# A change to a kernel

A Trainium2 kernel in raw Bass. Each change is traced through the code before it is run; then its result is given, and at the end why.

## The inputs

From the reference program:

~~~python
D_MODEL = 1024
BATCH = 1
SEQ = 512
DEPTH = 1
CHUNK = 64
Q_BLOCK = 128
N_MEM = 256
HEAD_DIM = 64
A_HEADS = 4
A_QK_DIM = HEAD_DIM
A_V_DIM = 2 * HEAD_DIM
B_HEADS = 8
B_DIM = HEAD_DIM
B_LEFT_CHUNKS = 8
B_BAND = B_LEFT_CHUNKS + 1
REL_CLIP = 128
C_HEADS = 4
C_DIM = 128
D_FF = 2816
ROPE_THETA = 10000.0
EPS = 1e-6
NEG = -1e30
N_BRANCH = 3
A_Q = A_HEADS * 2 * A_QK_DIM
A_V = A_HEADS * A_V_DIM
B_W = B_HEADS * B_DIM
C_W = C_HEADS * C_DIM
BRANCH_W = 512
IN_COLS = 2 * A_Q + A_V + 3 * B_W + C_W
_first_inputs = first_inputs
_narrow_inputs = first_inputs
MEM_LEN = 256
NSA_HEADS = 16
NSA_KV_GROUPS = 4
NSA_HPG = NSA_HEADS // NSA_KV_GROUPS
CMP_LEN = 32
CMP_STRIDE = 16
CMP_HIDDEN = 256
SEL_BLOCK = 64
SEL_TOPK = 8
WINDOW = 512
ROPE_THETA_2 = 500000.0
ROPE_DIM = HEAD_DIM // 4
RNN_WIDTH = D_MODEL
RNN_BLOCKS = 16
RNN_BLOCK_DIM = RNN_WIDTH // RNN_BLOCKS
CONV_WIDTH = 4
RGLRU_C = 8.0
XATTN_HEADS = 4
XATTN_WIDTH = XATTN_HEADS * HEAD_DIM
D_FF_2 = 4 * D_MODEL
def setup_inputs(seed=0):
    out = dict(first_inputs(seed))
    for name, value in second_inputs(seed + 1).items():
        if name != "x":
            out[name + "_2"] = value
    return out
def setup_inputs(seed=0):
    import zlib
    import numpy as np
    out = dict(_drawn_inputs(seed))
    spreads = {}
    factors = {'mem_2': 8.0,
     'g_mix_2': 8.0,
     'w_in_2': 8.0,
     'cmp_pos_k_2': 8.0,
     'cmp_pos_v_2': 64.0,
     'w_cmp_k1_2': 8.0,
     'w_cmp_k2_2': 8.0,
     'w_cmp_v1_2': 8.0,
     'w_cmp_v2_2': 8.0,
     'conv_w_2': 64.0,
     'conv_b_2': 64.0,
     'w_rg_a_2': 64.0,
     'b_rg_a_2': 64.0,
     'w_rg_i_2': 64.0,
     'b_rg_i_2': 64.0,
     'rg_lambda_2': 64.0,
     'g_mem_2': 8.0,
     'w_mem_kv_2': 8.0,
     'w_xo_2': 8.0,
     'w_o_2': 8.0,
     'g_mlp_2': 64.0,
     'g_final_2': 8.062,
     'w_up_2': 6.456,
     'w_down_2': 5.896}
    for name, (base, spread) in spreads.items():
        noise = np.random.default_rng([zlib.crc32(name.encode()), seed]).standard_normal(out[name].shape)
        drawn = base * np.exp(spread * noise) if base else spread * noise
        out[name] = __import__('jax').numpy.asarray(drawn.astype(out[name].dtype))
    for name, factor in factors.items():
        out[name] = (out[name] * factor).astype(out[name].dtype)
    return out
~~~

## The kernel

This version passes the check below. Parts that the changes do not touch are left out, as marked.

~~~python
import math
from contextlib import ExitStack
import numpy as np
import concourse.bass as bass
from concourse import mybir
F32 = mybir.dt.float32
F32R = mybir.dt.float32r
ACT = mybir.ActivationFunctionType
ALU = mybir.AluOpType
AX = mybir.AxisListType
P = 128
T = 512
TT = T // P
D = 1024
DC = D // P
MEM = 256
# ... lines 17 to 24 left out
HD = 64
LAMBDA_INIT = 0.8 - 0.6 * math.exp(-0.3 * 0)
# ... lines 27 to 37 left out
NVEC = _at
# ... lines 39 to 82 left out
def build(nc, a, out):
    ctx = ExitStack()
    with ctx:
        sem = lambda name: ctx.enter_context(nc.semaphore(name))
# ... lines 87 to 104 left out
        xT = place("xT", [P, DC, T])
# ... lines 106 to 108 left out
        wraw = [place(f"wraw{s}", [P, 2048]) for s in range(2)]
        whi = [place(f"whi{s}", [P, 2048], F32R) for s in range(2)]
        wlo = [place(f"wlo{s}", [P, 2048], F32R) for s in range(2)]
# ... lines 112 to 124 left out
        vec = place("vec", [P, NVEC])
# ... lines 126 to 128 left out
        gs = place("gs", [P, 8])
        lamw = place("lamw", [P, 8])
# ... lines 131 to 144 left out
        def V(name, c=0, n=1):
            at, _ = VEC_COLS[name]
            return vec[:, at + c:at + c + n]
# ... lines 148 to 152 left out
        mH = [place(f"mH{m}", [P, DC, MEM], F32R) for m in range(2)]
        mL = [place(f"mL{m}", [P, DC, MEM], F32R) for m in range(2)]
# ... lines 155 to 195 left out
        kct = place("kct", [NCMP, 4, HD])
# ... lines 197 to 227 left out
        oxL = place("oxL", [P, 2, T], F32R)
        yx = place("yx", [P, DC, T])
        y2H = place("y2H", [P, DC, T], F32R, at=arena + 40960)
        y2L = place("y2L", [P, DC, T], F32R, at=arena + 57344)
        assert top[0] <= arena + 16384 + 8192 + 16384 + 8192
        ps = [ctx.enter_context(nc.psum_tensor(f"ps{b}", [P, T], F32)) for b in range(8)]
        ident_in, vec_in, cst_in, x_in = sem("ident_in"), sem("vec_in"), sem("cst_in"), sem("x_in")
        mem_in = [sem(f"mem_in{m}") for m in range(2)]
# ... lines 236 to 241 stand in the diff
        pool_cst = sem("pool_cst")
        dve_step, act_step = sem("dve_step"), sem("act_step")
        sq_ready, sq_used = sem("sq_ready"), sem("sq_used")
        stat_full, sd_ready, diag_ready, rr_full = sem("stat_full"), sem("sd_ready"), sem("diag_ready"), sem("rr_full")
        h_tmp, h_hi, h_lo = sem("h_tmp"), sem("h_hi"), sem("h_lo")
        g_hi, g_lo, g_prod = sem("g_hi"), sem("g_lo"), sem("g_prod")
        tok_sq, tok_red, tok_sd, tok_ready = sem("tok_sq"), sem("tok_red"), sem("tok_sd"), sem("tok_ready")
        turn_full, turn_free = sem("turn_full"), sem("turn_free")
# ... lines 250 to 253 left out
        stages = {}
        count = {"k": 0, "b": [0] * 8, "s0": 0}
        def stage(name, its, src, shp, banks, rel):
            stages[name] = dict(its=its, src=src, shp=shp, k0=count["k"], m0=list(count["b"]), rel=rel,
# ... lines 258 to 263 left out
        def tok_stage(name, its, w, c0, step=512, b0=0):
            src = [lambda i, h=h: rows(w)[:, 4 * h:4 * h + 4, bass.ds(i * step + c0, 512)] for h in range(2)]
            n_banks = MT if name in ("mk", "mv", "m2") else TT
            stage(name, its, src, [(4, 512)] * 2, range(b0, b0 + n_banks), [None, b0 + n_banks - 1])
            stages[name]["b0"] = b0
        def quad_stage(name, its, w, c0, step=512, off=256):
            stage(name, its, [cols_of(w, c0, step), cols_of(w, c0 + off, step)], [(8, 256)] * 2, range(4), [1, 3])
# ... lines 271 to 273 left out
        def ffn_stages(n, wg, wu, wd):
            for half, (c0, its, nk) in enumerate(((0, 6, 12), (1536, 5, 10))):
                stage(f"up{n}{half}", its, [cols_of(wg, c0, 256), cols_of(wu, c0, 256)], [(8, 256)] * 2, range(4), [1, 3])
                down_stage(f"dn{n}{half}", 4, wd, 12 * half, nk)
        W2 = a["w_in_2"][0]
        tok_stage("mk", 1, a["w_mem_kv"][0], 0, b0=2)
# ... lines 280 to 315 left out
        def f32(ap):
            return ap.bitcast(F32)
# ... lines 318 to 327 left out
        for n, tiles, chunks in (("mk", MT, 4), ("m2", 0, 2), ("aq", 4, 4), ("ak", 4, 4), ("oa", 0, 4), ("bq", 4, 4),
                                 ("bk", 4, 4), ("cq", 4, 4), ("q0", 4, 4), ("q1", 4, 4), ("kk", 4, 4)):
# ... lines 330 to 337 left out
        sp_out, spilled, spill_back = sem("sp_out"), sem("spilled"), sem("spill_back")
        cmp_in, rg_in = sem("cmp_in"), sem("rg_in")
        bias_in = [sem(f"bias_in{h}") for h in range(2)]
        z_in = [sem(f"z_in{m}") for m in range(2)]
        xt_ready, x_turned, mem_norm_ready, mem_lo, mem_turned, mem_hi, mem_sd, mem_sq = (sem(x) for x in (
            "xt_ready", "x_turned", "mem_norm_ready", "mem_lo", "mem_turned", "mem_hi", "mem_sd", "mem_sq"))
        o_hi, o_lo, ox_hi, ox_lo, out_copied, out_turned = (sem(x) for x in ("o_hi", "o_lo", "ox_hi", "ox_lo", "out_copied", "out_turned"))
        cmp_rb, cmp_h, cmp_hid, cmp_o, cmp_copied, cmp_rope, cmp_turn = (sem(x) for x in (
            "cmp_rb", "cmp_h", "cmp_hid", "cmp_o", "cmp_copied", "cmp_rope", "cmp_turn"))
        xp_ready, xc_ready, rg_full, rg_sig, rg_u = (sem(x) for x in ("xp_ready", "xc_ready", "rg_full", "rg_sig", "rg_u"))
        lam_sum, lam_exp, y_done, y1_done, y2_done, merged = (sem(x) for x in ("lam_sum", "lam_exp", "y_done", "y1_done", "y2_done", "merged"))
        xp_zero, sp_in, sp_exp, sp_ready = (sem(x) for x in ("xp_zero", "sp_in", "sp_exp", "sp_ready"))
        rg_a, rg_t, rg_m2, rg_mult = (sem(x) for x in ("rg_a", "rg_t", "rg_m2", "rg_mult"))
        silu_done, gate_done, merge_done = sem("silu_done"), sem("gate_done"), sem("merge_done")
        out_act, out_dve, r_ready, acc_zero, qz_zero, vc_done, wrg_zero = (sem(x) for x in ("out_act", "out_dve", "r_ready", "acc_zero", "qz_zero", "vc_done", "wrg_zero"))
        attn_at = {}
        atc = [0, 0, 0, 0]
        for n, its, steps, turns, maps, groups in (("A", 2, 16, 8, 2, 2), ("B", 4, 8, 8, 4, 1), ("C", 2, 8, 8, 2, 2),
                                                   ("N0", 2, 36, 36, 18, 2), ("N1", 2, 36, 36, 18, 2),
                                                   ("X", 2, 8, 8, 4, 1)):
            attn_at[n] = dict(its=its, n=steps, S0=atc[0], T0=atc[1], M0=atc[2], O0=atc[3], turns=turns, maps=maps, groups=groups)
            atc = [atc[0] + its * steps, atc[1] + its * turns, atc[2] + its * maps, atc[3] + its * groups]
        s_full, s_taken, s_masked, s_exp, s_norm = (sem(x) for x in ("s_full", "s_taken", "s_masked", "s_exp", "s_norm"))
        t_full, t_free, pv_done, o_free = (sem(x) for x in ("t_full", "t_free", "pv_done", "o_free"))
        bias_ready, pair_ready = sem("bias_ready"), sem("pair_ready")
        oa_sq, oa_sd, oa_ready = (sem(x) for x in ("oa_sq", "oa_sd", "oa_ready"))
        S_RING, T_RING, PV_RING, O_RING = 4, 2, 3, 2
        def load_tile(sp, S, i, s):
            nk, nc_ = S["shp"][s]
            dst = wraw[s][:, 0:nk * nc_].rearrange("p (c n) -> p c n", c=nk)
            sp.dma_start(dst, S["src"][s](i)).then_inc(w_raw[s], 16)
        block = ctx.enter_context(nc.Block())
        @block.sync
        def _(sp):
            def memory(m, name):
                sp.dma_start(memx[m][:, :, :], a[name][0].rearrange("(m p) d -> p m d", p=P)).then_inc(mem_in[m], 16)
            def tokens(h):
                sp.dma_start(xin[:, 2 * h:2 * h + 2, :],
# ... lines 376 to 384 stand in the diff
                sp.wait_ge(w_lo[s], stages["mv"]["k0"])
                load_tile(sp, stages["mv"], 0, s)
            sp.dma_start(cst[:, P:NCST], a["cst"][:, P:NCST]).then_inc(cst_in, 16)
            for S in stages.values():
                if S["name"] in ("mk", "mv"):
                    continue
                def body(i, S=S):
                    for s in range(2):
                        sp.wait_ge(w_lo[s], i + S["k0"])
                        load_tile(sp, S, i, s)
                loop(sp, S["its"], body)
            for n in range(2):
                for tt, scaled in ((2 + n, out_dve), (n, out_act)):
                    sp.wait_ge(scaled, n + 1)
                    sp.dma_start(out[0, tt * P:(tt + 1) * P, :], xout[:, tt, :]).then_inc(sp_out, 16)
            sp.wait_ge(sp_out, 16 * TT)
        def pool_squares(pool, j, first=False):
# ... lines 402 to 404 left out
            with pool.Fori(0, DC // 2) as i:
                for s in range(2):
                    pool.wait_ge(sq_ready, i * 2 + (8 * j + s + 1))
                    pool.wait_ge(sq_used, i * 2 + (8 * j + s + 2))
                    pool.tensor_tensor(acc[:, :], acc[:, :], sqb[s][:, :], ALU.add).then_inc(sq_used, 1)
        @block.gpsimd
        def _(pool):
# ... lines 412 to 419 left out
            for h in range(8 + 2):
                if h >= 2:
# ... lines 422 to 427 left out
                    pool.tensor_tensor(b[:, :], bias_raw[:, h % 2, :], C("mask_chunk"), ALU.add).then_inc(bias_ready, 1)
# ... lines 429 to 437 left out
            with pool.Fori(0, DC) as i:
                for s, a_ in enumerate((acc, acc_g)):
                    pool.wait_ge(sq_ready, i * 2 + (8 * NORM["final"] + s + 1))
                    pool.wait_ge(sq_used, i * 2 + (8 * NORM["final"] + s + 2))
                    pool.tensor_tensor(a_[:, :], a_[:, :], sqb[s][:, :], ALU.add).then_inc(sq_used, 1)
            pool.wait_ge(h_tmp, 8)
            pool.dma_start(spill, xT[:, :, :].rearrange("p c t -> p (c t)")).then_inc(spilled, 16)
# ... lines 445 to 466 left out
            pool.wait_ge(pv_done, PV_RING + attn_at["X"]["M0"])
            pool.wait_ge(spilled, 16)
            pool.dma_start(xT[:, :, :].rearrange("p c t -> p (c t)"), spill).then_inc(spill_back, 16)
# ... lines 470 to 474 left out
            for c in range(DC - 1):
                pool.wait_ge(sq_ready, 8 * j + c + 1)
                pool.wait_ge(sq_used, 8 * j + c + 2)
                pool.tensor_tensor(acc[:, :], acc[:, :], sqb[c % 2][:, :], ALU.add).then_inc(sq_used, 1)
        class Order:
            def __init__(self, eng, sem_):
                self.eng, self.sem, self.n, self.i, self.per = eng, sem_, 0, None, 0
            def __call__(self, ins):
                ins.then_inc(self.sem, 1)
                self.n += 1
                self.eng.wait_ge(self.sem, self.n if self.i is None else self.i * self.per + self.n)
# ... lines 486 to 504 left out
        def act_split(act, S, s, i):
            if S["name"] == LAST and isinstance(i, int) and i == S["its"] - 1:
                return
            act.wait_ge(w_raw[s], i * 16 + 16 * (S["k0"] + 2))
# ... lines 509 to 512 left out
            act.activation(whi[s][:, :], wraw[s][:, :], ACT.Copy).then_inc(w_hi[s], 1)
        def dve_split(dve, S, s, i):
            if S["name"] == LAST and isinstance(i, int) and i == S["its"] - 1:
                return
            dve.wait_ge(w_hi[s], i + (S["k0"] + 2))
            dve.tensor_tensor(wlo[s][:, :], wraw[s][:, :], f32(whi[s][:, :]), ALU.subtract).then_inc(w_lo[s], 1)
# ... lines 519 to 628 left out
        def act_attention(act, names, o_to):
            seq, lag = steps(names)
            last = len(seq) - 1
            for slot in range(len(seq) + lag - 1):
# ... lines 633 to 646 left out
                if t >= 0 and seq[t].turned:
# ... lines 648 to 659 left out
                    act.activation(dst, src, ACT.Copy).then_inc(t_free, 1)
                for te in ((t - 4, t - 3, t - 2, t - 1, t) if t == last else (t - 4,)):
# ... lines 662 to 665 left out
                    act.activation(o_to(e), e.obank[:, :], ACT.Copy).then_inc(o_free, 1)
        def dve_attention(dve, order, names, mask_of, gate_of=None):
            seq, lag = steps(names)
            last = len(seq) - 1
            for slot in range(len(seq) + 1):
                if slot <= last:
# ... lines 672 to 674 left out
                    if e.m == "c":
# ... lines 676 to 678 left out
                        dve.tensor_tensor(v, v, st[:, 32:36].unsqueeze(2).broadcast_to([P, TT, NC32]), ALU.subtract).then_inc(s_masked, 1)
# ... lines 680 to 693 left out
                if slot:
# ... lines 695 to 703 left out
                    else:
# ... lines 705 to 708 left out
                        if e.kind == "A" and e.m == 1:
                            order(dve.tensor_tensor(st[:, 16 + c:17 + c], st[:, 16 + c:17 + c], gs[:, 3:4], ALU.mult))
                            dve.scalar_tensor_tensor(s_[:, 0:n], s_[:, 0:n], st[:, 16 + c:17 + c], seq[slot - 2].Sm[:, 0:n],
                                                     ALU.mult, ALU.add).then_inc(s_norm, 1)
# ... lines 713 to 727 left out
        def pe_cols(pe, S, banks, rh, rl, ready, n=T, fresh=False, between={}):
            def body(i, chunks_outside=False):
                for s in range(2):
                    nk, nc_ = S["shp"][s]
                    pe.wait_ge(w_lo[s], i + (S["k0"] + 1))
                    def product(g, b, kc):
                        at = kc * nc_ + g * P
                        return mm3(pe, ps[b][:, 0:n], whi[s][:, at:at + P], wlo[s][:, at:at + P],
# ... lines 736 to 759 left out
                if S["its"] < 4:
                    for i in range(1, S["its"]):
                        body(i)
                else:
                    with pe.Fori(1, S["its"]) as i:
                        body(i)
            else:
                loop(pe, S["its"], body)
# ... lines 768 to 774 stand in the diff
                    if s == 0 and k == 0:
                        pe.wait_ge(mm_free[b0 + t], free_before(S, b0 + t, i))
                    kc = 4 * s + k
                    if t == 0:
                        ready(pe, s, kc)
                    a_, b_ = lh[:, kc, t * P:(t + 1) * P], ll[:, kc, t * P:(t + 1) * P]
                    wh, wl = whi[s][:, k * 512:(k + 1) * 512], wlo[s][:, k * 512:(k + 1) * 512]
                    mm = mm3(pe, ps[b0 + t][:, :], a_, b_, wh, wl, kc == 0, kc == 7)
                    if kc == 7:
# ... lines 784 to 805 left out
        def pe_sums_pair(pe):
            j = NORM["g_mix"]
# ... lines 808 to 810 left out
        def pe_turn(pe, name, cols, nchunks, tiles=TT, src=None):
            t0, c0 = PREP[name]
# ... lines 813 to 818 left out
            for c in range(nchunks):
                if c0 + c >= 4:
                    pe.wait_ge(turn_free, c0 + c - 3)
# ... lines 822 to 824 left out
        def pe_last(pe):
# ... lines 826 to 834 left out
            for c in range(DC):
                i, s = c // 2, c % 2
                pe.wait_ge(w_lo[s], i + S["k0"] + 1)
# ... lines 838 to 887 left out
        def pv_pair(ob, qt, nk, val, src, start=True, stop=True):
            for kc in range(nk):
                for h in range(2):
                    mm = nc.tensor.matmul(ob[HD * h:HD * h + HD, qt * P:(qt + 1) * P], val(h, kc), src[h][:, kc * P:(kc + 1) * P],
                                          start=start and kc == 0, stop=stop and kc == nk - 1)
            return mm
        def pv_b(e, src, ob):
            return pv_pair(ob, e.map, e.map + 1, lambda h, kc: Vt[:, kc, e.i * P + HD * h:e.i * P + HD * h + HD], src)
        def pv_c(e, src, ob):
            at = (e.i * 2 + e.map) * P
            for kc in range(MT):
                mm = nc.tensor.matmul(ob[:, toks(e.qt)], mv[:, kc, at:at + P], src[:, kc, toks(e.qt)], start=kc == 0, stop=kc == MT - 1)
            return mm
        def pv_nx(e, src, ob):
            if e.kind == "X":
                return pv_pair(ob, e.map, MT, lambda h, kc: m2v[:, kc, (2 * e.i + h) * HD:(2 * e.i + h + 1) * HD], src)
            g, x = 2 * int(e.name[1]) + e.map % 2, e.map // 2
            if x == 0:
                for h in range(2):
                    mm = nc.tensor.matmul(ob[HD * h:HD * h + HD, :], vcp[:, g, :], src[h][:, :], start=True, stop=False)
                return mm
            qt = (x - 1) % 4
            at = (256 if x >= 5 else 0) + g * HD
# ... lines 911 to 918 stand in the diff
                for hc in range(2):
                    for k in range(16):
                        if hc == 0:
                            pe.wait_ge(cmp_rb, 16 * m + k + 1)
                        mm = pe.matmul(ps[4 + hc][:, 0:4 * NCMP], w1c[m][:, k, hc * P:(hc + 1) * P],
                                       RB[:, k, :, :].rearrange("p g n -> p (g n)"), start=k == 0, stop=k == 15)
                    mm.then_inc(cmp_h, 1)
                pe.wait_ge(cmp_hid, 2 * m + 2)
                for g in range(4):
                    for hc in range(2):
                        mm = pe.matmul(ps[6 + m][0:NCMP, g * HD:(g + 1) * HD], hid[:, hc, g * NCMP:(g + 1) * NCMP],
# ... lines 930 to 945 left out
        def _(pe):
            def turn_memory(m):
                pe.wait_ge(mem_in[m], 16)
                for n in range(4):
                    if m:
                        pe.wait_ge(mem_lo, 2 * n + 2)
# ... lines 952 to 955 left out
                    mm.then_inc(mem_turned, 1)
            def turn_tokens(c):
                if c < 4:
                    pe.wait_ge(mem_lo, 8 + 2 * c + 2)
                else:
                    pe.wait_ge(turn_free, c - 3)
                for t in range(TT):
                    mm = pe.transpose(ps[4 + c % 4][:, t * P:(t + 1) * P], xin[:, t, c * P:(c + 1) * P], ident)
# ... lines 964 to 969 stand in the diff
            turn_memory(0)
            pe_toks(pe, stages["mk"], 0, mH[0], mL[0], mem_ready(0), MT, fresh=True,
                    between={("chunk", 3): lambda: turn_memory(1)})
            pe.wait_ge(x_in, 32)
            pe_toks(pe, stages["mv"], 0, mH[0], mL[0], no_wait, MT, fresh=True,
                    between={("chunk", c): lambda c=c: turn_tokens(c) for c in range(4)})
            pe.wait_ge(xt_ready, 4)
            pe_turn(pe, "mk", mem_cols, 4, MT)
            pe_toks(pe, stages["m2"], 0, mH[1], mL[1], mem_ready(1), MT, fresh=True,
                    between={("chunk", c): lambda c=c: turn_tokens(4 + c) for c in range(4)})
            def turn_m2():
                pe.wait_ge(xt_ready, 6)
# ... lines 982 to 994 left out
            pe_attention(pe, ["A"], lambda e, q: QT[rows_of(e.m), e.i * 2 + e.h, toks(q)],
# ... lines 996 to 1003 left out
            pe_attention(pe, ["B"], lambda e, q: QT[rows_of(e.h), e.i, toks(q)], lambda e, n: KT[rows_of(e.h), e.i, 0:n], pv_b,
# ... lines 1005 to 1008 left out
            pe_attention(pe, ["C"], lambda e, q: QT[:, e.i * 2 + e.h, toks(q)], lambda e, n: mkT[:, e.i * 2 + e.h, 0:n], pv_c,
                         "cq", lambda e: 2 * e.i + e.h)
            attention_over(pe, "C")
            for n in range(3):
                def ready(pe_, s, kc, n=n):
                    if s == 1:
                        pe_.wait_ge(o_lo, 4 * n + kc + 1)
# ... lines 1016 to 1039 left out
            pe.wait_ge(w_lo[0], S["k0"] + 1)
# ... lines 1041 to 1045 left out
            pe.wait_ge(w_lo[1], S["k0"] + 1)
# ... lines 1047 to 1073 left out
            for s in range(2):
                pe.wait_ge(w_lo[s], S["k0"] + 1)
# ... lines 1076 to 1101 left out
        def act_hi(act, name, c):
            act.activation(hH[:, c, :], xT[:, c, :], ACT.Copy, scale=gain_of(name, c)).then_inc(h_hi, 1)
        def act_sq(act, j, c, i=0):
            act.wait_ge(sq_used, i * 2 + (8 * j + c + 1))
            act.activation(sqb[c % 2][:, :], xT[:, i * 2 + c, :], ACT.Square).then_inc(sq_ready, 1)
        def act_ffn_up(act, n, half):
            S = stages[f"up{n}{half}"]
            g0 = G0[f"{n}{half}"]
            def body(i):
# ... lines 1111 to 1114 left out
                for g in range(2):
                    act.wait_ge(mm_free[2 + g], free_after(S, 2 + g, i))
                    act.activation(gH[:, i * 2 + g, :], prod[g][:, :], ACT.Copy).then_inc(g_hi, 1)
                act_split(act, S, 1, i)
            loop(act, S["its"], body)
        def act_down(act, key, j=None, nxt=None):
            pair = j == NORM["final"]
            S = stages[key]
            def body(i):
                for s in range(2):
                    act_split(act, S, s, i)
                    if j is not None:
                        act.wait_ge(mm_free[2 * s], free_after(S, 2 * s, i))
                        if pair:
                            for m in range(2):
                                act.wait_ge(sq_used, i * 4 + (8 * j + 2 * s + m + 1))
                                gain = {"scale": vec[:, bass.ds(i * 2 + (VEC_COLS["final_norm"][0] + s), 1)]} if m else {}
                                act.activation(sqb[m][:, :], xT[:, i * 2 + s, :], ACT.Square, **gain).then_inc(sq_ready, 1)
# ... lines 1133 to 1141 left out
        def act_quad(act, name, evac, after=None):
# ... lines 1143 to 1152 left out
        def act_tok_norm(act, name, tiles, heads, tkb):
# ... lines 1154 to 1163 left out
            for t in range(tiles):
# ... lines 1165 to 1169 left out
                act.activation(tkb[:, t, :], ps[b0 + t][:, :], ACT.Copy, scale=st[:, at:at + 1]).then_inc(mm_free[b0 + t], 1)
# ... lines 1171 to 1178 left out
        def act_turned(act, name, n, dst, scale=1.0, w=T):
            _, c0 = PREP[name]
            for c in range(n):
                act.wait_ge(turn_full, c0 + c + 1)
                act.activation(dst(c), ps[4 + (c0 + c) % 4][:, 0:w], ACT.Copy, scale=scale).then_inc(turn_free, 1)
        def act_plain_toks(act, name, i, dst, tiles=TT, src=lambda t: ps[t][:, :], r_at=None):
            S = stages[name]
            for t in range(tiles):
                r = {} if r_at is None else {"scale": st[:, r_at + t:r_at + t + 1]}
                act.wait_ge(mm_full[t], full(S, t, i))
                act.activation(dst(t), src(t), ACT.Copy, **r).then_inc(mm_free[t], 1)
            act_split(act, S, 1, i)
        @block.scalar
        def _(act):
            act.wait_ge(pool_cst, 4)
            order = Order(act, act_step)
            act.activation(lamw[:, 7:8], eps[:, 0:1], ACT.Sqrt)
# ... lines 1196 to 1199 left out
            def mem_his(m, c0, c1):
                for c in range(c0, c1):
                    act.wait_ge(mem_turned, 4 * m + c // 2 + 1)
                    act.activation(mH[m][:, c, :], ps[4 + c // 2][:, (c % 2) * MEM:(c % 2 + 1) * MEM], ACT.Copy,
                                   scale=V("mem_norm" if m == 0 else "g_mem", c)).then_inc(mem_hi, 1)
            def token_his(c0, c1):
                for c in range(c0, c1):
                    act.wait_ge(xt_ready, c + 1)
# ... lines 1208 to 1218 stand in the diff
            mem_his(1, 0, 8)
            act_tok_norm(act, "mk", MT, 4, tkM)
            act_split(act, stages["mv"], 0, 0)
            token_his(0, 4)
            S = stages["mv"]
            for t in range(MT):
                act.wait_ge(mm_full[t], full(S, t, 0))
                act.activation(mv[:, t, :], ps[t][:, :], ACT.Copy, scale=st[:, 72 + t:73 + t]).then_inc(mm_free[t], 1)
            act_turned(act, "mk", 4, lambda c: mkT[:, c, :], V("c_k"), MEM)
# ... lines 1228 to 1232 left out
            for t in range(MT):
                r = st[:, 74 + t:75 + t]
                act.wait_ge(mm_full[2 + t], full(S, 2 + t, 0))
                act.activation(m2v[:, t, :], ps[2 + t][:, 256:512], ACT.Copy, scale=r)
                act.activation(tkM[:, t, 0:256], ps[2 + t][:, 0:256], ACT.Copy, scale=r).then_inc(mm_free[2 + t], 1)
            act_split(act, S, 1, 0)
            act_turned(act, "m2", 2, lambda c: m2kT[:, c, :], 1.0, MEM)
# ... lines 1240 to 1243 left out
            act.wait_ge(lam_sum, 1)
            act.activation(lamw[:, 2:4], lamw[:, 0:2], ACT.Exp).then_inc(lam_exp, 1)
# ... lines 1246 to 1280 left out
            def split_o(n):
                if n == 2:
                    act.wait_ge(mm_full[3], full(stages["gate0"], 3, 3))
                for c in range(4):
                    act.activation(oH[n % 2][:, c, :], oT[:, 4 * n + c, :], ACT.Copy).then_inc(o_hi, 1)
# ... lines 1286 to 1289 left out
            for n in range(3):
                S = stages[f"gate{n}"]
                def body(i, S=S, n=n):
                    for g in range(2):
                        act.wait_ge(mm_free[g], free_after(S, g, i))
                        act.activation(sg[g][:, :], sg[g][:, :], ACT.Sigmoid,
                                       bias=vec[:, bass.ds(i * 2 + (VEC_COLS["b_gate"][0] + 8 * n + g), 1)]).then_inc(gate_done, 1)
                    act_split(act, S, 0, i)
                    act_split(act, S, 1, i)
                    if n == 2:
                        for g in range(2):
                            act.wait_ge(y_done, i * 2 + (g + 1))
                            act.activation(yH[:, i * 2 + g, :], y[:, i * 2 + g, :], ACT.Copy).then_inc(h_hi, 1)
# ... lines 1303 to 1305 left out
            def resid_evac(name, j, nxt):
                S = stages[name]
                def evac(i, b):
                    act.wait_ge(mm_free[b], free_after(S, b, i))
                    act.wait_ge(sq_used, 8 * j + 4 * i + b + 1)
                    act.activation(sqb[b % 2][:, :], xT[:, 4 * i + b, :], ACT.Square).then_inc(sq_ready, 1)
# ... lines 1312 to 1326 left out
            for m in range(2):
# ... lines 1328 to 1334 left out
                act.activation(dst, ps[6 + m][0:NCMP, 0:256].rearrange("p (g d) -> p g d", g=4), ACT.Copy).then_inc(cmp_copied, 1)
# ... lines 1336 to 1338 left out
            act.activation(lamw[:, 6:7], lamw[:, 4:5], ACT.Copy).then_inc(vc_done, 1)
# ... lines 1340 to 1342 left out
            for c in range(DC):
                for m, (t, n) in enumerate(((rg, "b_rg_a"), (gi, "b_rg_i"))):
                    act.wait_ge(rg_full, 2 * c + m + 1)
                    act.activation(t[:, c, :], ps[4 + 2 * (c % 2) + m][:, :], ACT.Sigmoid, bias=V(n, c)).then_inc(rg_sig, 1)
# ... lines 1347 to 1370 left out
            for n, name in enumerate(("ksv", "kwv")):
# ... lines 1372 to 1375 left out
                for t in range(TT):
# ... lines 1377 to 1379 left out
                    act.activation(v2[:, t, 256 * n:256 * n + 256], ps[t][:, 256:512], ACT.Copy, scale=r).then_inc(mm_free[t], 1)
# ... lines 1381 to 1390 left out
            act.wait_ge(o_free, O_RING + attn_at["X"]["O0"] + 2)
            for c in range(2):
                act.activation(oxH[:, c, :], ox[:, c, :], ACT.Copy).then_inc(ox_hi, 1)
            act_quad(act, "m0", gate_evac("m0"))
            S = stages["xo"]
            for s in range(2):
                for g in range(4):
                    b = 4 * s + g
                    act.wait_ge(mm_full[b], full(S, b, 0))
                    act.activation(yx[:, b, :], ps[b][:, :], ACT.Copy).then_inc(mm_free[b], 1)
                act_split(act, S, s, 0)
            last_gate = gate_evac("m2g")
            def y2_hi(c):
                act.wait_ge(y2_done, c + 1)
                act.activation(y2H[:, c, :], yacc[:, c, :], ACT.Copy).then_inc(h_hi, 1)
# ... lines 1406 to 1415 left out
            for half in range(2):
                S = stages[f"mu{half}"]
                def body(i, S=S, half=half):
                    g0 = 16 * half
                    k0 = G0[f"m{half}"]
                    for b in range(4):
                        act.wait_ge(mm_free[b], free_after(S, b, i))
                        act.activation(gH[:, i * 4 + b, :], act_t[b % 2][:, :], ACT.Square).then_inc(g_hi, 1)
                        act.wait_ge(g_lo, i * 4 + (k0 + b - 1))
# ... lines 1425 to 1431 left out
            for c in range(DC):
# ... lines 1433 to 1438 left out
                if c:
                    act.wait_ge(out_turned, c)
                    act.activation(xout[:, :, (c - 1) * P:c * P], ps[6 + (c - 1) % 2][:, :].rearrange("p (q d) -> p q d", q=TT),
                                   ACT.Copy).then_inc(out_copied, 1)
# ... lines 1443 to 1446 left out
            for q in range(2):
                r = st[:, 4 + q:5 + q]
                act.activation(xout[:, q, 0:D - P], xout[:, q, 0:D - P], ACT.Copy, scale=r)
                act.activation(xout[:, q, D - P:D], ps[7][:, q * P:(q + 1) * P], ACT.Copy, scale=r).then_inc(out_act, 1)
# ... lines 1451 to 1455 left out
        def dve_spread(dve, order, n, to=Rb):
            dve.wait_ge(rr_full, n)
            order(dve.tensor_copy(to, ps[5][:, :]))
        def dve_h_lo(dve, name, c):
            dve.wait_ge(h_hi, c + (8 * HSET[name] + 1))
            dve.scalar_tensor_tensor(hL[:, c, :], xT[:, c, :], gain_of(name, c), f32(hH[:, c, :]),
                                     ALU.mult, ALU.subtract).then_inc(h_lo, 1)
        def dve_ffn_up(dve, n, half):
            S = stages[f"up{n}{half}"]
            g0 = G0[f"{n}{half}"]
            def body(i):
# ... lines 1467 to 1475 left out
                for g in range(2):
                    dve.wait_ge(g_hi, i * 2 + (g0 + g + 1))
                    dve.tensor_tensor(gL[:, i * 2 + g, :], prod[g][:, :], f32(gH[:, i * 2 + g, :]), ALU.subtract).then_inc(g_lo, 1)
                dve_split(dve, S, 1, i)
            loop(dve, S["its"], body)
        def dve_down(dve, order, key, scale, nxt=None, factor=None):
            S = stages[key]
            def body(i):
                for s in range(2):
# ... lines 1485 to 1490 left out
                    dve.scalar_tensor_tensor(x_, src, scale, x_, ALU.mult, ALU.add).then_inc(mm_free[2 * s], 1)
# ... lines 1492 to 1509 left out
        def dve_tok_norm(dve, order, name, tiles, heads, tkb, rope=None):
# ... lines 1511 to 1515 left out
            for t in range(tiles):
                dve.wait_ge(tok_sq, r0 + t + 1)
                dve.tensor_reduce(nst[:, 0, t, 0:heads], sqb[t % 2][:, :].rearrange("p (h d) -> p h d", h=heads), AX.X, ALU.add).then_inc(tok_red, 1)
            if name != "cq":
                dve_split(dve, S, 1, 0)
            for t in range(tiles):
# ... lines 1522 to 1528 left out
                else:
                    order(dve.tensor_tensor(v, v, r, ALU.mult))
                    c_ = rtab[:, rope, t, :].unsqueeze(1).broadcast_to([P, heads, HD])
                    s_ = rtab[:, rope + 1, t, :].unsqueeze(1).broadcast_to([P, heads, HD])
# ... lines 1533 to 1537 left out
                    dve.tensor_tensor(v, t1, t2, ALU.add).then_inc(tok_ready, 1)
            if name == "cq":
                dve_split(dve, S, 1, 0)
        def dve_tok_rope(dve, order, name, stage_name, i):
            S = stages[stage_name]
            for t in range(TT):
# ... lines 1544 to 1551 left out
                dve.tensor_tensor(x1, rn[0][:, :, :], rn[1][:, :, :], ALU.subtract)
                dve.tensor_tensor(x2, rn[2][:, :, :], rn[3][:, :, :], ALU.add).then_inc(tok_ready, 1)
                if t < TT - 1:
                    dve.wait_ge(tok_ready, PREP[name][0] + t + 1)
            dve_split(dve, S, 1, i)
        @block.vector
        def _(dve):
            order = Order(dve, dve_step)
            for b in range(8):
                dve.memset(st[:, 80 + b:81 + b], 0.0).then_inc(mm_free[b], 1)
            dve.memset(st[:, 88:89], 0.0).then_inc(t_free, T_RING)
# ... lines 1563 to 1568 stand in the diff
            dve.tensor_scalar(gs[:, 2:3], V("c_q"), P ** -0.5, None, ALU.mult)
            dve.tensor_tensor(V("g_mix", 0, 8), V("g_mix", 0, 8), V("final_norm", 0, 8), ALU.mult)
            order(dve.tensor_tensor(V("lam", 0, 64), V("lam", 0, 64), V("lam", 64, 64), ALU.mult))
# ... lines 1572 to 1590 stand in the diff
            mem_los(1, 0, 8)
            dve_tok_norm(dve, order, "mk", MT, 4, tkM)
            for c in range(4):
                token_chunk(c)
            dve_split(dve, stages["mv"], 0, 0)
            for c in range(4):
                dve_h_lo(dve, "ffn1", c)
            dve_split(dve, stages["mv"], 1, 0)
            for c in (4, 5):
                token_chunk(c)
            dve_h_lo(dve, "ffn1", 4)
            token_chunk(6)
            dve_h_lo(dve, "ffn1", 5)
            token_chunk(7)
# ... lines 1605 to 1615 left out
            order(dve.tensor_tensor(lamw[:, 4:5], lamw[:, 3:4], lamw[:, 2:3], ALU.subtract))
            dve.tensor_scalar(gs[:, 3:4], lamw[:, 4:5], -LAMBDA_INIT, None, ALU.add)
            cos_, sin_ = (C(n).rearrange("p (q d) -> p q d", q=TT) for n in ("cosA", "sinA"))
            for r, (n, scale) in enumerate((("a_qg", HD ** -0.5), ("a_kg", 1.0))):
                g_ = lambda a_, b_: V(n, a_, b_).unsqueeze(1).broadcast_to([P, TT, b_])
                if scale != 1.0:
                    order(dve.tensor_scalar(V(n, 0, 64), V(n, 0, 64), scale, None, ALU.mult))
# ... lines 1623 to 1656 left out
            def split_o(n):
                for c in range(4):
                    dve.wait_ge(o_hi, 4 * n + c + 1)
                    dve.tensor_tensor(oL[n % 2][:, c, :], oT[:, 4 * n + c, :], f32(oH[n % 2][:, c, :]), ALU.subtract).then_inc(o_lo, 1)
            split_o(0)
            split_o(1)
            for n in range(3):
                S = stages[f"gate{n}"]
                def body(i, S=S, n=n):
# ... lines 1666 to 1682 left out
                    if n == 2:
                        for g in range(2):
                            dve.wait_ge(h_hi, i * 2 + (8 * HSET["y1"] + g + 1))
                            dve.tensor_tensor(yL[:, i * 2 + g, :], y[:, i * 2 + g, :], f32(yH[:, i * 2 + g, :]),
                                              ALU.subtract).then_inc(h_lo, 1)
# ... lines 1688 to 1690 left out
            def resid(name, nxt):
                S = stages[name]
                def work(i, b):
                    dve.wait_ge(mm_full[b], full(S, b, i))
                    x_ = xT[:, 4 * i + b, :]
                    dve.tensor_tensor(x_, ps[b][:, :], x_, ALU.add).then_inc(mm_free[b], 1)
# ... lines 1697 to 1725 left out
                        dve.scalar_tensor_tensor(xT[:, c, :], xT[:, c, :], V("final_norm", c), ps[6][:, :],
                                                 ALU.mult, ALU.mult).then_inc(h_tmp, 1)
# ... lines 1728 to 1730 left out
            def blocks(m):
                dve.wait_ge(z_in[m], 16 * 8)
                for k in range(16):
                    if m and not k:
                        dve.wait_ge(cmp_h, 2)
                    dve.tensor_scalar(RB[:, k, :, :], Z[m][:, :, 2 * k:2 * k + 16 * (NCMP - 1) + 1:16],
                                      V("pos_k" if m == 0 else "pos_v", k), None, ALU.add).then_inc(cmp_rb, 1)
# ... lines 1738 to 1754 left out
            dve.tensor_tensor(x2, r_[2], r_[3], ALU.add).then_inc(cmp_rope, 1)
# ... lines 1756 to 1760 left out
            dve.tensor_tensor(L(0), L(5), V("rg_lambda", 0, 8), ALU.max).then_inc(sp_in, 1)
# ... lines 1762 to 1793 left out
            for c in range(DC):
                dve.wait_ge(rg_t, c + 1)
                order(dve.tensor_tensor(rt2[c % 2][:, :], av[:, c, :], av[:, c, :], ALU.mult))
                dve.scalar_tensor_tensor(rg[:, c, :], rt2[c % 2][:, :], 1.0, rg[:, c, :], ALU.add, ALU.mult).then_inc(rg_m2, 1)
# ... lines 1798 to 1840 left out
            for c in range(2):
                dve.wait_ge(ox_hi, c + 1)
                dve.tensor_tensor(oxL[:, c, :], ox[:, c, :], f32(oxH[:, c, :]), ALU.subtract).then_inc(ox_lo, 1)
# ... lines 1844 to 1853 left out
            def y2_lo(c):
                dve.wait_ge(h_hi, 8 * HSET["y2"] + c + 1)
                dve.tensor_tensor(y2L[:, c, :], yacc[:, c, :], f32(y2H[:, c, :]), ALU.subtract).then_inc(h_lo, 1)
# ... lines 1857 to 1867 left out
            for half in range(2):
                S = stages[f"mu{half}"]
                def body(i, S=S, half=half):
                    g0 = 16 * half
                    k0 = G0[f"m{half}"]
                    def lo(c):
                        dve.wait_ge(g_prod, i * 4 + (g0 + c + 3))
                        dve.tensor_tensor(gL[:, i * 4 + c, :], prod[c % 2][:, :], f32(gH[:, i * 4 + c, :]), ALU.subtract).then_inc(g_lo, 1)
# ... lines 1876 to 1889 left out
            for c in range(DC):
# ... lines 1891 to 1893 left out
                dve.tensor_tensor(x_, ps[2 * s][:, :], x_, ALU.add).then_inc(mm_free[2 * s], 1)
# ... lines 1895 to 1897 left out
                dve.tensor_scalar(htmp[s][:, :], x_, V("g_final", c), None, ALU.mult).then_inc(h_tmp, 1)
# ... lines 1899 to 1911 left out
def lay_out(inputs):
    arrays = {n: np.ascontiguousarray(inputs[n]) for n in _INS}
    vec = np.zeros((P, NVEC), np.float32)
# ... lines 1915 to 1920 left out
    for name, src in (("ffn1_norm", "ffn1_norm"), ("mix_norm", "mix_norm"), ("mem_norm", "mem_norm"),
                      ("ffn2_norm", "ffn2_norm"), ("final_norm", "final_norm"), ("g_mix", "g_mix_2"),
                      ("g_mem", "g_mem_2"), ("g_mlp", "g_mlp_2"), ("g_final", "g_final_2"), ("a_sub", "a_sub_norm"),
                      ("c_q", "c_q_norm"), ("c_k", "c_k_norm"), ("b_gate", "b_gate"), ("conv_w", "conv_w_2"),
                      ("conv_b", "conv_b_2"), ("b_rg_a", "b_rg_a_2"), ("b_rg_i", "b_rg_i_2"), ("rg_lambda", "rg_lambda_2"),
                      ("pos_k", "cmp_pos_k_2"), ("pos_v", "cmp_pos_v_2")):
        put(name, by_chunk(g[src]))
    for name, src in (("b_q", "b_q_norm"), ("b_k", "b_k_norm")):
# ... lines 1929 to 1949 left out
~~~

## The check

Each version is built for the chip and then run in the instruction-level simulator with its race detector on. The run must end, and the outputs must be finite and agree with the reference within bounds. A version can fail by a data race, a semaphore race, a deadlock, NaN or inf, wrong values, a read of memory that it has not written, or a refusal by the build. The simulator fills memory that was never written with NaN and refuses most reads of bytes that still belong to an earlier tile. The race detector takes semaphore waits and drains, with what follows from them, as order. Queue order serves between TensorE's matmuls and transposes, except in the row-tile case below; on another engine it does not order a compute instruction's write after an earlier compute instruction's read, whatever the distance. It also counts as data races, when nothing orders them, two engines on one PSUM bank and 32-partition quadrant, reads included; two matmuls from different row tiles of one tiling mode into one bank and quadrant; and two Pool instructions in which different Q7 cores both read or both write the same 16 partitions, the cores being counted from each operand's start partition. A wait on an engine's compute instruction covers its earlier compute instructions. Most reads of SBUF or PSUM bytes last written under another tensor's name are refused, padding included.

## Change 1, to the kernel above

~~~diff
--- before.py
+++ after.py
@@ -236,6 +236,7 @@
         w_raw = [sem(f"w_raw{s}") for s in range(2)]
         w_hi = [sem(f"w_hi{s}") for s in range(2)]
         w_lo = [sem(f"w_lo{s}") for s in range(2)]
+        mk_raw, mk_hi, mk_lo = sem("mk_raw"), sem("mk_hi"), sem("mk_lo")
         slot0_used = sem("slot0_used")
         mm_full = [sem(f"mm_full{b}") for b in range(8)]
         mm_free = [sem(f"mm_free{b}") for b in range(8)]
@@ -376,9 +377,13 @@
                              a["x"][0].rearrange("(m p) d -> p m d", p=P)[:, 2 * h:2 * h + 2, :]).then_inc(x_in, 16)
             sp.dma_start(cst[:, 0:P], a["cst"][:, 0:P]).then_inc(ident_in, 16)
             memory(0, "mem")
-            sp.dma_start(vec[:, :], a["vec"]).then_inc(vec_in, 16)
             for s in range(2):
-                load_tile(sp, stages["mk"], 0, s)
+                w = stages["mk"]["src"][s](0)
+                for h, landed in ((0, mk_raw), (1, w_raw[s])):
+                    sp.dma_start(wraw[s][:, 1024 * h:1024 * h + 1024].rearrange("p (c n) -> p c n", c=2),
+                                 w[:, 2 * h:2 * h + 2, :]).then_inc(landed, 16)
+                if s == 0:
+                    sp.dma_start(vec[:, :], a["vec"]).then_inc(vec_in, 16)
             memory(1, "mem_2")
             for s in range(2):
                 tokens(s)
@@ -768,7 +773,8 @@
         def pe_toks(pe, S, i, lh, ll, ready, tiles=TT, fresh=False, between={}):
             b0 = S["b0"]
             for s in range(2):
-                pe.wait_ge(w_lo[s], i + (S["k0"] + 1))
+                if S["name"] != "mk":
+                    pe.wait_ge(w_lo[s], i + (S["k0"] + 1))
                 outside = fresh and s == 0
                 for n in range(4 * tiles):
                     k, t = (n // tiles, n % tiles) if outside else (n % 4, n // 4)
@@ -911,8 +917,8 @@
             return pv_pair(ob, qt, qt + 1, lambda h, kc: v2[:, kc, at:at + HD], src, start=False, stop=x == 8)
         def rows_of(n):
             return slice(HD * n, HD * n + HD)
-        def toks(q):
-            return slice(q * P, (q + 1) * P)
+        def toks(q, n=P):
+            return slice(q * n, (q + 1) * n)
         def pe_compress(pe):
             pe.wait_ge(cmp_in, 64)
             for m in range(2):
@@ -964,6 +970,11 @@
                 mm.then_inc(x_turned, 1)
             def mem_ready(m):
                 def ready(pe_, s, kc):
+                    if m == 0:
+                        if kc % 4 < 3:
+                            pe_.wait_ge(mk_lo, 3 * s + kc % 4 + 1)
+                        else:
+                            pe_.wait_ge(w_lo[s], 1)
                     pe_.wait_ge(mem_lo, 8 * m + kc + 1)
                 return ready
             pe.wait_ge(ident_in, 16)
@@ -1208,11 +1219,16 @@
                     act_hi(act, "ffn1", c)
                     act_sq(act, 0, c)
             mem_squares(0)
-            act.wait_ge(vec_in, 16)
             for s in range(2):
-                act.wait_ge(w_raw[s], 16)
-                act.activation(whi[s][:, :], wraw[s][:, :], ACT.Copy).then_inc(w_hi[s], 1)
-                mem_his(0, 4 * s, 4 * s + 4)
+                for k in range(4):
+                    if k == 0:
+                        act.wait_ge(mk_raw, 16 * (s + 1))
+                    if k == 2:
+                        act.wait_ge(w_raw[s], 16)
+                    act.activation(whi[s][:, toks(k, T)], wraw[s][:, toks(k, T)], ACT.Copy).then_inc(mk_hi if k < 3 else w_hi[s], 1)
+                    if k == 0 and s == 0:
+                        act.wait_ge(vec_in, 16)
+                    mem_his(0, 4 * s + k, 4 * s + k + 1)
             mem_squares(1)
             act.activation(st[:, 68:72], st[:, 64:68], ACT.Sqrt, bias=eps[:, 0:1], scale=1.0 / D).then_inc(mem_sd, 1)
             act_split(act, stages["mk"], 0, 0)
@@ -1563,6 +1579,24 @@
             dve.memset(st[:, 89:90], 0.0).then_inc(pv_done, PV_RING)
             dve.memset(st[:, 90:91], 0.0).then_inc(o_free, O_RING)
             dve.memset(st[:, 91:92], 0.0).then_inc(g_prod, 2)
+            def mem_los(m, c0, c1):
+                for c in range(c0, c1):
+                    dve.wait_ge(mem_hi, c + 1 if m == 0 else 8 + c // 2 * 2 + 2)
+                    dve.scalar_tensor_tensor(mL[m][:, c, :], ps[4 + c // 2][:, (c % 2) * MEM:(c % 2 + 1) * MEM],
+                                             V("mem_norm" if m == 0 else "g_mem", c), f32(mH[m][:, c, :]),
+                                             ALU.mult, ALU.subtract).then_inc(mem_lo, 1)
+            def token_chunk(c):
+                dve.wait_ge(x_turned, c + 1)
+                dve.tensor_copy(xT[:, c, :], ps[4 + c % 4][:, :]).then_inc(xt_ready, 1)
+            for s in range(2):
+                for k in range(4):
+                    if k < 3:
+                        dve.wait_ge(mk_hi, 3 * s + k + 1)
+                    else:
+                        dve.wait_ge(w_hi[s], 1)
+                    dve.tensor_tensor(wlo[s][:, toks(k, T)], wraw[s][:, toks(k, T)], f32(whi[s][:, toks(k, T)]),
+                                      ALU.subtract).then_inc(mk_lo if k < 3 else w_lo[s], 1)
+                    mem_los(0, 4 * s + k, 4 * s + k + 1)
             dve.wait_ge(vec_in, 16)
             dve.tensor_scalar(gs[:, 0:1], V("a_sub"), 1.0 - LAMBDA_INIT, None, ALU.mult)
             dve.tensor_scalar(gs[:, 1:2], V("b_q"), HD ** -0.5, None, ALU.mult)
@@ -1572,19 +1606,6 @@
             order(dve.tensor_tensor(V("lam", 128, 64), V("lam", 128, 64), V("lam", 192, 64), ALU.mult))
             dve.tensor_reduce(lamw[:, 0:1], V("lam", 0, 64), AX.X, ALU.add)
             dve.tensor_reduce(lamw[:, 1:2], V("lam", 128, 64), AX.X, ALU.add).then_inc(lam_sum, 1)
-            def mem_los(m, c0, c1):
-                for c in range(c0, c1):
-                    dve.wait_ge(mem_hi, 8 * m + c // 2 * 2 + 2)
-                    dve.scalar_tensor_tensor(mL[m][:, c, :], ps[4 + c // 2][:, (c % 2) * MEM:(c % 2 + 1) * MEM],
-                                             V("mem_norm" if m == 0 else "g_mem", c), f32(mH[m][:, c, :]),
-                                             ALU.mult, ALU.subtract).then_inc(mem_lo, 1)
-            def token_chunk(c):
-                dve.wait_ge(x_turned, c + 1)
-                dve.tensor_copy(xT[:, c, :], ps[4 + c % 4][:, :]).then_inc(xt_ready, 1)
-            for s in range(2):
-                dve.wait_ge(w_hi[s], 1)
-                dve.tensor_tensor(wlo[s][:, :], wraw[s][:, :], f32(whi[s][:, :]), ALU.subtract).then_inc(w_lo[s], 1)
-                mem_los(0, 4 * s, 4 * s + 4)
             dve.wait_ge(mem_sd, 1)
             dve.reciprocal(st[:, 72:76], st[:, 68:72]).then_inc(mem_norm_ready, 1)
             dve_split(dve, stages["mk"], 0, 0)
~~~

### Trace

1. The hunks in order.
   - Semaphores: `mk_raw`, `mk_hi` and `mk_lo` are added.
   - Sync queue: each `mk` tile goes from one DMA to two halves, the first on `mk_raw`, the second on `w_raw[s]`; `vec` moves behind slot 0's halves.
   - `pe_toks`: the `w_lo` wait is skipped for `mk`.
   - `toks` gains a width.
   - `mem_ready(0)` waits on `mk_lo` or `w_lo[s]`.
   - ScalarE: splits `whi[s]` in four 512-column pieces, interleaved with `mem_his(0, ...)`, which reads ps4 to ps7.
   - VectorE: does the same for `wlo[s]` and `mem_los(0, ...)`, ahead of the `vec_in` wait, with a changed `mem_hi` count.
   - The old VectorE block is removed, its two helpers having moved up.

2. Shapes. The `tok_stage` source has 4 chunks of 512 columns. Half h takes chunks 2h and 2h+1 into columns 1024h to 1024h+1023, viewed as c=2, n=512. Both halves fill all 2048 columns. `toks(k, T)` gives 0:512, 512:1024, 1024:1536 and 1536:2048. The default `n=P` leaves older calls unchanged. Pieces 0 and 1 lie in the first half, 2 and 3 in the second, and the waits at k == 0 and k == 2 match.

3. The second halves' counts. `w_raw[s]` receives 16 from one DMA. The next load of each slot sits behind `sp.wait_ge(w_lo[s], stages["mv"]["k0"])`, or the generic `w_lo` wait, so no second DMA of that semaphore is in flight. The increment and the wait of 16 pair one to one.

4. The first halves' counts. Both s trips use `(0, mk_raw)` with `.then_inc(landed, 16)`. The order issued is slot 0 half 0 (mk_raw), slot 0 half 1, vec, slot 1 half 0 (mk_raw), slot 1 half 1. The sync queue has no wait between them. ScalarE at s=0 executes `act.wait_ge(mk_raw, 16)`, at s=1 `act.wait_ge(mk_raw, 32)`. Can the first wait be met by the wrong DMA?

5. The Trainium skill's DMA page says that a DMA's increment arrives as up to 16 independent engine completions, that DMAs from one issuing engine do not complete in FIFO order, and that two DMAs in flight on one semaphore can fill each other's counts. Here, for example, 12 increments of slot 0 plus 4 of slot 1 meet the wait of 16. The value 16 does not identify slot 0's half. Nothing holds slot 1's DMA until that wait has passed: its issue depends on no ScalarE result. So slot 1's increment is unordered with the wait of 16, and different increments can meet it. The wait of 32 needs everything and is sound. `x_in`, by contrast, is waited at 32 by TensorE after both DMAs, and `mem_in`, `w_raw` and `bias_in` are one per slot. This suspicion stands.

6. The consequence for data: ScalarE's k=0 piece reads `wraw[0][:, 0:512]` under that wait, so the DMA write of those bytes is not surely ordered before the read either. The same defect thus touches memory as well.

7. The `mem_hi` count. Chunks 0 and 1 share ps4 through `ps[4 + c // 2]`. The old wait was 2 for both; the new one is `c + 1 if m == 0`, so VectorE reads ps4 columns 0:256 once `mem_hi` is 1. ScalarE after that increment does `whi` piece 1 and then `mem_his(0, 1, 2)`, whose only wait is `act.wait_ge(mem_turned, 1)`, already met. Its read of ps4 columns 256:512 has no wait on `mem_lo`. Does `mk_hi` separate them? VectorE's chunk 0 read comes before its `mk_hi` wait of 2, so it is not held behind ScalarE's piece 1, nor is ScalarE held behind VectorE. The PSUM page counts reads by two engines of one bank and quadrant as a collision even at disjoint columns. Chunks 2 and 3 on ps5 repeat it, as do 4, 5 and 6, 7. This is a second fault, a bank conflict.

8. Other banks. While ScalarE reads chunk 2 on ps5, VectorE may read chunk 1 on ps4: different banks, no conflict. `turn_memory(1)` waits for `mem_lo` 2n+2, hence for both of VectorE's reads of bank 4+n, which follow ScalarE's `mem_hi`; for n=0 chunk 1's `mem_lo` requires `mem_hi` 2. That refill is ordered.

9. TensorE waits. For s=0, `ready` asks `mk_lo` 1, 2, 3 and then `w_lo[0]` 1; for s=1, 4, 5, 6 and then `w_lo[1]` 1. VectorE increments in exactly that order, 3 per slot on `mk_lo` and one on `w_lo[s]`. In the outer case t == 0 comes first for each k; in the inner case the t=0 pass covers all four k. The skipped `w_lo` wait is replaced for every piece.

10. Cycles. ScalarE waits on DMAs and `mem_turned`; VectorE waits on `mk_hi`, `w_hi`, `mem_hi`; TensorE waits on VectorE. `turn_memory(1)` in mk's chunk 3 needs `mem_lo` up to 8, which VectorE produces without a TensorE step beyond `turn_memory(0)`. No cycle appears.

11. `vec` before its wait. VectorE reads `V("mem_norm")` before its own `vec_in` wait. Its `mem_hi` wait of 1 follows ScalarE's chunk 0, which follows `act.wait_ge(vec_in, 16)`. That closes the read. Moving the `gs` and `lam` work later on VectorE keeps its own `vec_in` wait in front, and `lam_sum` is still produced.

12. Weighing. Two faults are met on the printed lines. The shared `mk_raw` is met at ScalarE's very first new wait, before any new PSUM read, and holds on every schedule, since two unordered DMAs feed a wait at the halfway count. The ps4 conflict comes a few instructions later and would be reported as a data race if the semaphore were accepted. The forecast is a semaphore race first, with the bank conflict as the close second.

Verdict before the run: it fails with a semaphore race (chance of passing: 4 in 100).

### Result

The version failed with a semaphore race.

~~~text
SemaphoreRace: Activation (I-9273) waits for semaphore $112 mk_raw >= 16, which can be met by SP (I-182) (incremented it to 16) and also by SP (I-185) (incremented it to 32): on hardware the wait may pass after either.
~~~

## Trying a fix

Step 5 found this: I-182 and I-185 are the first-half loads of slots 0 and 1, sharing `mk_raw`, and I-9273 is ScalarE's wait for 16. Each slot needs its own semaphore. Step 7's bank conflict needs the pairwise `mem_hi` count back.

~~~diff
--- before.py
+++ after.py
@@ -237,5 +237,6 @@
         w_hi = [sem(f"w_hi{s}") for s in range(2)]
         w_lo = [sem(f"w_lo{s}") for s in range(2)]
-        mk_raw, mk_hi, mk_lo = sem("mk_raw"), sem("mk_hi"), sem("mk_lo")
+        mk_raw = [sem(f"mk_raw{s}") for s in range(2)]
+        mk_hi, mk_lo = sem("mk_hi"), sem("mk_lo")
         slot0_used = sem("slot0_used")
         mm_full = [sem(f"mm_full{b}") for b in range(8)]
@@ -380,5 +381,5 @@
             for s in range(2):
                 w = stages["mk"]["src"][s](0)
-                for h, landed in ((0, mk_raw), (1, w_raw[s])):
+                for h, landed in ((0, mk_raw[s]), (1, w_raw[s])):
                     sp.dma_start(wraw[s][:, 1024 * h:1024 * h + 1024].rearrange("p (c n) -> p c n", c=2),
                                  w[:, 2 * h:2 * h + 2, :]).then_inc(landed, 16)
@@ -1223,5 +1224,5 @@
                 for k in range(4):
                     if k == 0:
-                        act.wait_ge(mk_raw, 16 * (s + 1))
+                        act.wait_ge(mk_raw[s], 16)
                     if k == 2:
                         act.wait_ge(w_raw[s], 16)
@@ -1582,5 +1583,5 @@
             def mem_los(m, c0, c1):
                 for c in range(c0, c1):
-                    dve.wait_ge(mem_hi, c + 1 if m == 0 else 8 + c // 2 * 2 + 2)
+                    dve.wait_ge(mem_hi, 8 * m + c // 2 * 2 + 2)
                     dve.scalar_tensor_tensor(mL[m][:, c, :], ps[4 + c // 2][:, (c % 2) * MEM:(c % 2 + 1) * MEM],
                                              V("mem_norm" if m == 0 else "g_mem", c), f32(mH[m][:, c, :]),
~~~

Each `mk_raw[s]` now receives one DMA's 16, so its wait names one load. VectorE reads a bank only after both ScalarE reads of it, and ScalarE's pieces wait on nothing from VectorE, so the pair count closes no cycle. One semaphore more should fit, though left-out lines hide the total. Left-out users of `vec` or `whi` are the remaining risk. Chance of passing: 88 in 100.

The patched version passed the check.

The run confirms that the four edits together pass; the patched version was not run on a chip. The patch cures the shared count with one semaphore per slot. The `mem_hi` hunk was not run alone, so the bank conflict is not proven by a message. That hunk gives up part of the overlap: VectorE's even chunks wait for ScalarE's read of the next one. The quartered split and the early start on half a tile remain.

## Why change 1 failed

The deciding rule is in the checker's message and in the Trainium skill's DMA page: two DMAs in flight on one semaphore can fill each other's counts, so a wait below their total names neither. Before the change each slot's tile came by one DMA on its own `w_raw[s]`. For the bank the rule is the skill's PSUM page: two engines may not read one bank and quadrant at once. The pairwise `mem_hi` count kept them apart.

A chip could be harmed too: the split of `wraw[0][:, 0:512]` could start on bytes not yet landed. The failing version was not run on a chip.

The trace in hindsight. The forecast was right, and steps 4 and 5 decided it. Step 5's remark on `bias_in` rests on the printed declaration, as its DMA lines are left out.

Step 7's second fault was not reported by the failing run. Whether the checker would have reported that pair was not tried, since no run had the semaphores mended and the old count left in.

To carry over. When a load is split into several DMAs that may be in flight together, check that no wait below the combined total sits on a semaphore they share. Also check, where two chunks share a PSUM bank, that per-chunk waits do not let two engines access the same bank and 32-partition quadrant at the same time.
